# A change to a kernel

A Trainium2 kernel in Tile. Each change is traced through the code before it is run; then its result is given, and at the end why.

## The inputs

From the reference program:

~~~python
D_MODEL = 1024
BATCH = 1
SEQ = 512
DEPTH = 2
CHUNK = 64
N_A_LAYERS = DEPTH // 2
N_B_LAYERS = DEPTH - N_A_LAYERS
A_HEADS = 4
A_DV = D_MODEL // A_HEADS
A_DQK = A_DV // 2
A_QK_W = A_HEADS * A_DQK
A_V_W = A_HEADS * A_DV
A_PROJ = 2 * A_QK_W + 2 * A_V_W + 2 * A_HEADS
B_HEADS = 16
B_DH = D_MODEL // B_HEADS
B_KV_PROJ = 2 * D_MODEL + B_HEADS
Q_BLOCK = 128
D_FF = 4 * D_MODEL
EPS = 1e-6
kernel_name = "yoco_mlstm_fox_adaln_encoder"
_drawn_inputs = setup_inputs
def setup_inputs(seed: int = 0) -> dict:
    key = jax.random.key(seed)
    ks = jax.random.split(key, 17)
    f32 = jnp.float32
    nrm = lambda k, shape: jax.random.normal(k, shape, f32)
    d = D_MODEL
    return {
        "x": nrm(ks[0], (BATCH, SEQ, d)),
        "c": nrm(ks[1], (BATCH, d)),
        "ada_w": nrm(ks[2], (DEPTH, d, 6 * d)) * (0.5 * d ** -0.5),
        "ada_b": nrm(ks[3], (DEPTH, 6 * d)) * 0.02,
        "a_w_in": nrm(ks[4], (N_A_LAYERS, d, A_PROJ)) * d ** -0.5,
        "a_b_i": nrm(ks[5], (N_A_LAYERS, A_HEADS)) * 0.1,
        "a_b_f": jnp.linspace(3.0, 6.0, A_HEADS, dtype=f32)[None, :] + 0.1 * nrm(ks[6], (N_A_LAYERS, A_HEADS)),
        "a_head_gain": 1.0 + 0.02 * nrm(ks[7], (N_A_LAYERS, A_HEADS, A_DV)),
        "a_w_out": nrm(ks[8], (N_A_LAYERS, A_V_W, d)) * A_V_W ** -0.5,
        "kv_gain": 1.0 + 0.02 * nrm(ks[9], (d,)),
        "b_w_kv": nrm(ks[10], (d, B_KV_PROJ)) * d ** -0.5,
        "b_fg_bias": jnp.linspace(1.0, 5.0, B_HEADS, dtype=f32) + 0.1 * nrm(ks[11], (B_HEADS,)),
        "b_w_q": nrm(ks[12], (N_B_LAYERS, d, d)) * d ** -0.5,
        "b_w_out": nrm(ks[13], (N_B_LAYERS, d, d)) * d ** -0.5,
        "mlp_w1": nrm(ks[14], (DEPTH, d, D_FF)) * d ** -0.5,
        "mlp_w2": nrm(ks[15], (DEPTH, D_FF, d)) * D_FF ** -0.5,
        "final_gain": 1.0 + 0.02 * nrm(ks[16], (d,)),
    }
def setup_inputs(seed=0):
    import zlib
    import numpy as np
    out = dict(_drawn_inputs(seed))
    spreads = {}
    factors = {'a_b_i': 8.0, 'a_head_gain': 8.0, 'kv_gain': 8.0, 'final_gain': 2.857}
    for name, (base, spread) in spreads.items():
        noise = np.random.default_rng([zlib.crc32(name.encode()), seed]).standard_normal(out[name].shape)
        drawn = base * np.exp(spread * noise) if base else spread * noise
        out[name] = __import__('jax').numpy.asarray(drawn.astype(out[name].dtype))
    for name, factor in factors.items():
        out[name] = (out[name] * factor).astype(out[name].dtype)
    return out
~~~

## The kernel

This version passes the check below.

~~~python
from contextlib import ExitStack
import concourse.bass as bass
import concourse.tile as tile
from concourse import mybir
from concourse._compat import with_exitstack
from concourse.masks import make_identity
F32 = mybir.dt.float32
F32R = mybir.dt.float32r
BF16 = mybir.dt.bfloat16
AF = mybir.ActivationFunctionType
ALU = mybir.AluOpType
AX = mybir.AxisListType
P = 128
D = 1024
S = 512
NJ = D // P
NT = S // P
EPS = 1e-6
HA, DQK, DV = 4, 128, 256
HB, DH = 16, 64
QSCALE = DQK ** -0.5
KSCALE = DH ** -0.5
NEG = -1.0e30
GSLOT = 2 * (DV + 2)
FILL = [(2, 2, 2, 2)] * 6 + [(0, 1, 1, 1), (1, 1, 1, 0)]
MID = 5
RATES = (1.0, 1.0, 1.0, 2.8, 1.05)
C_ADAB, C_HG, C_KV, C_FG, C_C, C_GA, C_GB = 0, 96, 104, 112, 120, 128, 129
N_COLS = 130
SH1, SC1, G1, SH2, SC2, G2 = range(6)
FULL = slice(0, S)
HALF = [slice(0, 256), slice(256, 512)]
@with_exitstack
def tile_encoder(ctx: ExitStack, tc, x, cols, sel, adaw0, adaw, win, wga, woa, wkv, wgb, wq, wob, w1, w2, out):
    nc = tc.nc
    mm = nc.tensor.matmul
    act = nc.scalar.activation
    dve = nc.vector
    stt = nc.vector.scalar_tensor_tensor
    const = ctx.enter_context(tc.tile_pool(name="const", bufs=1))
    xp = ctx.enter_context(tc.tile_pool(name="xp", bufs=NJ))
    wrp = ctx.enter_context(tc.tile_pool(name="wrp", bufs=3))
    wlp = ctx.enter_context(tc.tile_pool(name="wlp", bufs=5))
    whp = ctx.enter_context(tc.tile_pool(name="whp", bufs=5))
    gp = ctx.enter_context(tc.tile_pool(name="gp", bufs=40))
    sm = ctx.enter_context(tc.tile_pool(name="sm", bufs=16))
    gw = ctx.enter_context(tc.tile_pool(name="gw", bufs=2))
    pp = ctx.enter_context(tc.tile_pool(name="pp", bufs=1, space=bass.MemoryType.PSUM))
    cnt = [0]
    def nm(s):
        cnt[0] += 1
        return f"{s}_{cnt[0]}"
    def slot(dt=F32, n=S, name="g", tag="g"):
        if tag == "g":
            return gp.tile([P, GSLOT], dt, name=nm(name), tag="g")[:, :n]
        return gp.tile([P, S], dt, name=nm(name), tag=tag, bufs=8)[:, :n]
    def temp(name="t"):
        return gp.tile([P, 256], F32, name=nm(name), tag="t", bufs=8)
    def small(n, name="s"):
        return sm.tile([P, 16], F32, name=nm(name), tag="s")[:, :n]
    turn = [0]
    def bank(name, tag):
        return pp.tile([P, S], F32, name=nm(name), tag=tag, bufs={"A": 4, "B": 3, "C": 1}[tag])
    def flip():
        turn[0] ^= 1
        return ("AAAA", "BBBC")[turn[0]]
    nc.scalar.preload_act_table_set("natural_log_exp_and_others")
    col = const.tile([P, N_COLS], F32, name="col")
    nc.sync.dma_start(col, cols)
    xt = [xp.tile([P, S], F32, name=f"x{j}", tag="x") for j in range(NJ)]
    def colv(i, n=1, p0=0, p1=P):
        return col[p0:p1, i:i + n]
    cond = const.tile([P, NJ], F32, name="cond")
    act(cond, colv(C_C, NJ), AF.Exp, scale=-1.0)
    dve.tensor_scalar(cond, cond, 1.0, None, ALU.add)
    dve.reciprocal(cond, cond)
    dve.tensor_tensor(cond, cond, colv(C_C, NJ), op=ALU.mult)
    condb = slot(n=32 * NJ, name="condb").rearrange("p (j o) -> p j o", o=32)
    dve.tensor_copy(condb, cond.rearrange("p (j o) -> p j o", o=1).broadcast_to([P, NJ, 32]))
    ident = const.tile([P, P], F32, name="ident")
    make_identity(nc, ident)
    identb = const.tile([P, P], BF16, name="identb")
    dve.tensor_copy(identb, ident)
    ones_d = const.tile([P, P], F32, name="ones_d")
    nc.gpsimd.memset(ones_d, 1.0 / D)
    ones32 = const.tile([P, 32], F32, name="ones32")
    nc.gpsimd.memset(ones32, 1.0)
    maskb = const.tile([P, P], BF16, name="maskb")
    nc.gpsimd.memset(maskb, 0.0)
    nc.gpsimd.affine_select(maskb, maskb, pattern=[[-1, P]], compare_op=ALU.is_ge, fill=NEG, base=0, channel_multiplier=1)
    eps = const.tile([P, 1], F32, name="eps")
    nc.gpsimd.memset(eps, EPS)
    one = const.tile([P, 1], F32, name="one")
    nc.gpsimd.memset(one, 1.0)
    mod = [const.tile([P, 48], F32, name=f"mod{l}") for l in range(2)]
    omsc = [const.tile([P, 16], F32, name=f"omsc{l}") for l in range(2)]
    def modc(l, v, j):
        return mod[l][:, 8 * v + j:8 * v + j + 1]
    def raw_unit(ap):
        r = wrp.tile([P, 2, S], F32, name=nm("raw"), tag="raw")
        nc.sync.dma_start(r.rearrange("p a b -> p (a b)"), ap)
        return r
    def split(dst_hi, dst_lo, src):
        nc.scalar.copy(dst_hi, src)
        dve.tensor_tensor(dst_lo, src, dst_hi.bitcast(F32), op=ALU.subtract)
    def unit(ap, quiet=False):
        r = raw_unit(ap)
        lo = wlp.tile([P, 2, S], F32R, name=nm("wlo"), tag="wlo")
        hi = whp.tile([P, 2, S], F32R, name=nm("whi"), tag="whi")
        split(hi, lo, r)
        if not quiet:
            tick()
        return hi, lo
    def ada_rows(ps, n=P):
        rows = slot(name="adarow")[0:n]
        nc.scalar.copy(rows, ps[0:n])
        return rows
    def ada_cols(rows, n=P):
        tp = bank("adaT", "C")
        for b in range(4):
            nc.tensor.transpose(tp[:, b * n:(b + 1) * n], rows[:, b * P:(b + 1) * P], ident[0:n, 0:n])
        return tp
    def ada_first(q):
        ps = bank("ada", "C")
        for kp in range(4):
            for kk in range(2):
                k = 2 * kp + kk
                c = 32 * (k % 4)
                u = slot(name="u", tag=("kt", "qt")[q % 2])
                nc.sync.dma_start(u, adaw0[q, kp, :, kk * S:kk * S + S])
                mm(ps[c:c + 32, :], condb[:, k, :], u, start=k < 4, stop=k >= 4)
        tp = ada_cols(ada_rows(ps))
        t = small(4, "adat")
        dve.tensor_reduce(t, tp.rearrange("p (b c) -> p b c", c=P)[:, :, 0:P:32], axis=AX.X, op=ALU.add)
        j = 2 * q
        dve.tensor_tensor(mod[0][:, j:j + 2], t[:, 0:2], colv(C_ADAB + j, 2), op=ALU.add)
        stt(omsc[0][:, j:j + 2], t[:, 2:4], 1.0, colv(C_ADAB + 8 + j, 2), op0=ALU.add, op1=ALU.add)
    fill = []
    def ada_dve(l, vs):
        acc, st = {}, {}
        ng = 2 * len(vs)
        n = 32 * ng
        def step(g, kp):
            if kp == 0:
                acc[g] = gp.tile([P, S], F32, name=nm("adaacc"), tag="acc", bufs=4)
            q = 2 * (6 * l + vs[0] - 2) + g
            for kk in range(2):
                k = 2 * kp + kk
                u = wrp.tile([P, S], F32, name=nm("araw"), tag="araw", bufs=2)
                nc.sync.dma_start(u, adaw[q // 4, q % 4, kp, :, kk * S:kk * S + S])
                if k == 0:
                    dve.tensor_scalar(acc[g], u, cond[:, k:k + 1], None, ALU.mult)
                else:
                    stt(acc[g], u, cond[:, k:k + 1], acc[g], op0=ALU.mult, op1=ALU.add)
        def rows():
            ps = bank("ada", "C")
            last = mm(ps[n - 32:n, :], ones32, acc[ng - 1], start=True, stop=True)
            with tc.issue_after(last.ins):
                for g in range(ng - 1):
                    mm(ps[32 * g:32 * g + 32, :], ones32, acc[g], start=True, stop=True)
            st["rows"] = ada_rows(ps, n)
        def finish():
            tp = ada_cols(st["rows"], n)
            o = 8 * vs[0]
            dve.tensor_tensor(
                mod[l][:, o:o + 4 * ng].rearrange("p (c b) -> p c b", b=4),
                tp[:, 0:4 * n].rearrange("p (b q) -> p q b", q=n)[:, 0:n:32, :],
                colv(C_ADAB + 48 * l + o, 4 * ng).rearrange("p (c b) -> p c b", b=4), op=ALU.add)
            for v in vs:
                if v in (SC1, SC2):
                    o = 8 * (v // 3)
                    dve.tensor_scalar(omsc[l][:, o:o + 8], mod[l][:, 8 * v:8 * v + 8], 1.0, None, ALU.add)
        for g in range(ng):
            for kp in range(4):
                fill.append((l, vs[0], lambda g=g, kp=kp: step(g, kp), False))
        fill.append((l, vs[0], rows, True))
        fill.append((l, vs[0], finish, True))
    rate = [0.0, 0.0]
    held = [""]
    def tick():
        rate[1] += rate[0]
        while rate[1] >= 1.0 and fill and not (fill[0][3] and "C" in held[0]):
            rate[1] -= 1.0
            fill.pop(0)[2]()
    def need(l, v):
        while fill and fill[0][:2] <= (l, v):
            fill.pop(0)[2]()
    def squares(js, sl, acc=None, add=None):
        new = temp if sl.stop - sl.start <= 256 else slot
        for j in js:
            sq = new(name="sq")
            act(sq, xt[j][:, sl], AF.Square)
            if acc is None:
                acc = sq
            else:
                (add or dve).tensor_tensor(acc, acc, sq, op=ALU.add)
        return acc
    def rstd(sl, accs, r=None):
        n = sl.stop - sl.start
        ps = bank("ms", "C")
        for i, acc in enumerate(accs):
            mm(ps[:, :n], ones_d, acc, start=i == 0, stop=i == len(accs) - 1)
        r = r if r is not None else (temp if n <= 256 else slot)(name="rstd")
        act(r, ps[:, :n], AF.Ln, bias=eps)
        act(r, r, AF.Exp, scale=-0.5)
        return r
    low = {}
    def squares_low():
        low["acc"] = squares(range(4), FULL, add=nc.gpsimd)
    def rstd_half(i, r=None, last=8):
        accs = [squares(range(4, last), HALF[i], low["acc"][:, HALF[i]])]
        if last < 8:
            accs.append(squares(range(last, 8), HALF[i]))
        return rstd(HALF[i], accs, r)
    def modulated(l, vsh, osc, r, sl, hi, lo, js=range(NJ)):
        n = sl.stop - sl.start
        new = temp if n <= 256 else slot
        for j in js:
            w = new(name="w")
            stt(w, xt[j][:, sl], omsc[l][:, osc + j:osc + j + 1], r, op0=ALU.mult, op1=ALU.mult)
            sh = modc(l, vsh, j)
            act(hi[j][:, sl], w, AF.Identity, bias=sh)
            stt(lo[j][:, sl], w, sh, hi[j][:, sl].bitcast(F32), op0=ALU.add, op1=ALU.subtract)
    def prod3(us, ps, k, m, sl, rhi, rlo):
        wh, wl = us[k // 2]
        kk = k % 2
        c = slice(m * P, (m + 1) * P)
        mm(ps[:, sl], wh[:, kk, c], rlo[k][:, sl], start=k == 0, stop=False)
        mm(ps[:, sl], wl[:, kk, c], rhi[k][:, sl], start=False, stop=False)
        mm(ps[:, sl], wh[:, kk, c], rhi[k][:, sl], start=False, stop=k == NJ - 1)
    def gemm_a(aps, rhi, rlo, evac, halves=False, tag=None, between=None, us=None, mid=None, pre=None):
        us = us or (pre["us"] if pre else [])
        def step(ps, k, m, sl):
            prod3(us, ps, k, m, sl, rhi, rlo)
        sl = HALF[0] if halves else FULL
        tg = tag or flip()
        if mid:
            tg = tg.replace("C", "A")
        held[0] = tg
        ps = [pre["ps"] if pre and m == 0 else bank("ga", tg[m]) for m in range(4)]
        for k in range(NJ):
            if mid and k == MID:
                mid()
            if len(us) <= k // 2:
                us.append(unit(aps[k // 2], mid is not None))
            for m in range(4):
                if not (pre and m == 0 and k < pre["k"]):
                    step(ps[m], k, m, sl)
        for m in range(4):
            evac(m, ps[m], sl)
        if between:
            between()
        if halves:
            sl = HALF[1]
            tg = tag or flip()
            if mid:
                tg = {"BBBC": "BBBA", "AAAA": "AAAB"}[tg]
            if between:
                for m in range(4):
                    p = bank("ga", tg[m])
                    for k in range(NJ):
                        step(p, k, m, sl)
                    evac(m, p, sl)
            else:
                ps = [bank("ga", tg[m]) for m in range(4)]
                for k in range(NJ):
                    for m in range(4):
                        step(ps[m], k, m, sl)
                for m in range(4):
                    evac(m, ps[m], sl)
    def gemm_b(aps, lhi, llo, evac, halves=False, tag=None, mid=None):
        tg = tag or flip()
        if mid:
            tg = tg.replace("C", "A")
        held[0] = tg
        us = []
        for ts in ((0, 1), (2, 3)) if halves else (range(NT),):
            ps = {t: bank("gb", tg[t]) for t in ts}
            for k in range(NJ):
                if mid and k == MID and ts[0] == 0:
                    mid()
                if len(us) <= k // 2:
                    us.append(unit(aps[k // 2]))
                wh, wl = us[k // 2]
                kk = k % 2
                for t in ts:
                    c = slice(t * P, (t + 1) * P)
                    mm(ps[t], lhi[k][:, c], wl[:, kk], start=k == 0, stop=False)
                    mm(ps[t], llo[k][:, c], wh[:, kk], start=False, stop=False)
                    mm(ps[t], lhi[k][:, c], wh[:, kk], start=False, stop=k == NJ - 1)
            for t in ts:
                evac(t, ps[t])
    def gate_weights(wg, groups):
        G = whp.tile([P, NJ, P], F32R, name=nm("G"), tag="whi")
        nc.gpsimd.memset(G.bitcast(F32), 0.0)
        n = wg.shape[2]
        gr = gw.tile([P, NJ, 16], F32, name=nm("gr"), tag="gr")[:, :, :n]
        nc.sync.dma_start(gr, wg)
        for (c0, c1, o) in groups:
            nc.scalar.copy(G[:, :, o:o + c1 - c0], gr[:, :, c0:c1])
            dve.tensor_tensor(G[:, :, 64 + o:64 + o + c1 - c0], gr[:, :, c0:c1],
                              G[:, :, o:o + c1 - c0].bitcast(F32), op=ALU.subtract)
        return G
    def gates(G, rhi, rlo):
        ps = bank("gate", "B")
        for k in range(NJ):
            mm(ps, G[:, k], rlo[k], start=k == 0, stop=False)
            mm(ps, G[:, k], rhi[k], start=False, stop=k == NJ - 1)
        lo = slot(name="glo")
        nc.scalar.copy(lo[0:64], ps[64:128])
        return ps, lo
    def neg_logf_cumsum(z, n):
        a = slot(name="az")[0:n]
        act(a, z, AF.Abs)
        act(a, a, AF.Exp, scale=-1.0)
        act(a, a, AF.Ln, bias=one[0:n])
        b = slot(name="bz")[0:n]
        act(b, z, AF.Relu, scale=-1.0)
        dve.tensor_tensor(a, a, b, op=ALU.add)
        G = slot(name="G")[0:n]
        on = slot(name="on")[0:n]
        dve.memset(on, 1.0)
        dve.tensor_tensor_scan(G, on, a, 0.0, op0=ALU.mult, op1=ALU.add)
        return G, on
    def out_proj(l, w, yh, yl, between, pre=None):
        for gi in range(2):
            def ev(m, ps, sl, gi=gi):
                j = 4 * gi + m
                stt(xt[j][:, sl], ps[:, sl], modc(l, G1, j), xt[j][:, sl], op0=ALU.mult, op1=ALU.add)
            gemm_a([w[gi, i] for i in range(4)], yh, yl, ev, halves=gi == 1, between=between if gi == 1 else None,
                   pre=None if gi else pre)
            if gi == 0:
                squares_low()
    def mlstm(l, hhi, hlo, G0, uq, between):
        qh, ql, kh, kl = [], [], [], []
        def ev_q(m, ps, sl):
            qh.append(slot(F32R, name="qh", tag="qt"))
            ql.append(slot(F32R, name="ql", tag="qt"))
            act(qh[m], ps, AF.Copy, scale=QSCALE)
            stt(ql[m], ps, QSCALE, qh[m].bitcast(F32), op0=ALU.mult, op1=ALU.subtract)
        def ev_k(m, ps, sl):
            kh.append(slot(F32R, name="kh", tag="kt"))
            kl.append(slot(F32R, name="kl", tag="kt"))
            split(kh[m], kl[m], ps)
        gemm_a([win[0, i] for i in range(4)], hhi, hlo, ev_q, tag="AAAA", us=uq)
        psg, glo = gates(G0, hhi, hlo)
        zz = slot(name="zz")
        stt(zz[0:64], psg[0:64], colv(C_GA, 1, 0, 64), glo[0:64], op0=ALU.add, op1=ALU.add)
        G, on = neg_logf_cumsum(zz[32:36], 4)
        pk = slot(name="pk")
        dve.memset(pk[0:64], 0.0)
        g = pk[0:4]
        dve.tensor_tensor(g, zz[0:4], G, op=ALU.add)
        M = slot(name="M")[0:4]
        dve.tensor_tensor_scan(M, on[0:4], g, 0.0, op0=ALU.mult, op1=ALU.max)
        e = slot(name="e")[0:4]
        dve.tensor_tensor(e, G, M, op=ALU.subtract)
        act(pk[32:36], e, AF.Exp)
        mr = slot(F32R, name="mr")
        dve.memset(mr[0:64].bitcast(F32), 0.0)
        nc.scalar.copy(mr[0:4], M)
        dve.tensor_tensor(mr[32:36], M, mr[0:4].bitcast(F32), op=ALU.subtract)
        tp = bank("gT", "C")
        for t in range(NT):
            nc.tensor.transpose(tp[:, t * 64:(t + 1) * 64], pk[0:64, t * P:(t + 1) * P], ident[0:64, 0:64])
        gc = const.tile([P, NT, 64], F32, name="gc")
        nc.scalar.copy(gc.rearrange("p t c -> p (t c)"), tp[:, :NT * 64])
        gemm_a([win[1, i] for i in range(4)], hhi, hlo, ev_k, tag="AAAA")
        rate[0] = RATES[1]
        vh, vl, sig = {}, {}, {}
        def ev_v(c):
            def f(t, ps):
                a = slot(F32R, GSLOT, name="vh").rearrange("p (h d) -> p h d", h=2)
                b = slot(F32R, GSLOT, name="vl").rearrange("p (h d) -> p h d", h=2)
                vh[t, c], vl[t, c] = a, b
                split(a[:, :, :DV], b[:, :, :DV], ps.rearrange("p (h d) -> p h d", h=2))
                for dst, val in ((a, 1.0), (b, 0.0)):
                    nc.gpsimd.affine_select(dst[:, :, DV:DV + 2], a[:, :, 0:2].bitcast(F32), pattern=[[0, 2], [0, 2]],
                                            compare_op=ALU.is_gt, fill=val, base=-1, channel_multiplier=0)
            return f
        def ev_o(c):
            def f(t, ps):
                a, s = slot(name="oa"), slot(name="os")
                act(a, ps, AF.Abs)
                dve.tensor_scalar(s, ps, 0.0, None, ALU.min)
                act(a, a, AF.Exp, scale=-1.0)
                act(a, a, AF.Ln, bias=one)
                dve.tensor_tensor(s, s, a, op=ALU.subtract)
                act(s, s, AF.Exp)
                sig[t, c] = s
            return f
        A = {}
        def scores(h):
            mb = bank("mb", "C")
            mm(mb, selr[:, h], mr[0:64], start=True, stop=True)
            for grp in ((0,), (1,), (2, 3)):
                ps = bank("sT", "B")
                W = slot(name="W")
                o = 0
                offs = []
                for j in grp:
                    n = S - j * P
                    ks = slice(j * P, (j + 1) * P)
                    q = slice(j * P, S)
                    mm(ps[:, o:o + n], kh[h][:, ks], ql[h][:, q], start=True, stop=False)
                    mm(ps[:, o:o + n], kl[h][:, ks], qh[h][:, q], start=False, stop=False)
                    mm(ps[:, o:o + n], kh[h][:, ks], qh[h][:, q], start=False, stop=True)
                    act(W[:, o:o + n], mb[:, q], AF.Exp, bias=gc[:, j, h:h + 1], scale=-1.0)
                    nc.gpsimd.affine_select(W[:, o:o + P], W[:, o:o + P], pattern=[[1, P]],
                                            compare_op=ALU.is_ge, fill=0.0, base=0, channel_multiplier=-1)
                    offs.append((j, o))
                    o += n
                dve.tensor_tensor(W[:, :o], ps[:, :o], W[:, :o], op=ALU.mult)
                ah, al = slot(F32R, name="ah"), slot(F32R, name="al")
                split(ah[:, :o], al[:, :o], W[:, :o])
                for j, oo in offs:
                    A[h, j] = (ah, al, oo)
        def mix(h):
            c, hh = h // 2, h % 2
            Dn = small(NT, "Dn")
            sq = small(NT, "ss")
            for i in range(NT):
                ps = bank("num", "B")
                n = DV + 2
                for j in range(i + 1):
                    ah, al, o = A[h, j]
                    b = slice(o + (i - j) * P, o + (i - j + 1) * P)
                    mm(ps[:, :n], ah[:, b], vl[j, c][:, hh], start=j == 0, stop=False)
                    mm(ps[:, :n], al[:, b], vh[j, c][:, hh], start=False, stop=False)
                    mm(ps[:, :n], ah[:, b], vh[j, c][:, hh], start=False, stop=j == i)
                d = slice(hh * DV, (hh + 1) * DV)
                junk = temp(name="junk")
                act(junk, ps[:, :DV], AF.Square, accum_out=sq[:, i:i + 1])
                act(Dn[:, i:i + 1], ps[:, DV:DV + 1], AF.Abs)
                dve.tensor_tensor(sig[i, c][:, d], ps[:, :DV], sig[i, c][:, d], op=ALU.mult)
            dve.tensor_tensor(Dn, Dn, gc[:, :, 32 + h], op=ALU.max)
            dve.reciprocal(Dn, Dn)
            dve.tensor_tensor(sq, sq, Dn, op=ALU.mult)
            dve.tensor_tensor(sq, sq, Dn, op=ALU.mult)
            act(sq, sq, AF.Ln, scale=1.0 / DV, bias=eps)
            act(sq, sq, AF.Exp, scale=-0.5)
            dve.tensor_tensor(sq, sq, Dn, op=ALU.mult)
            for i in range(NT):
                d = slice(hh * DV, (hh + 1) * DV)
                dve.tensor_scalar(sig[i, c][:, d], sig[i, c][:, d], sq[:, i:i + 1], None, ALU.mult)
        yh, yl = [None] * NJ, [None] * NJ
        def ytrans(h):
            for f in range(2 * h, 2 * h + 2):
                ps = bank("yT", "C")
                b = slice((f % 4) * P, (f % 4 + 1) * P)
                for i in range(NT):
                    nc.tensor.transpose(ps[:, i * P:(i + 1) * P], sig[i, h // 2][:, b], ident)
                gn = colv(C_HG + f)
                yh[f], yl[f] = slot(F32R, name="yh", tag="kt"), slot(F32R, name="yl", tag="qt")
                act(yh[f], ps, AF.Copy, scale=gn)
                stt(yl[f], ps, gn, yh[f].bitcast(F32), op0=ALU.mult, op1=ALU.subtract)
        def vg(c):
            gemm_b([win[2 + c, i] for i in range(4)], hhi, hlo, ev_v(c), tag="AAAA", halves=c == 1)
        def og(c):
            gemm_b([win[4 + c, i] for i in range(4)], hhi, hlo, ev_o(c), tag="AAAA")
        vg(0)
        scores(0)
        scores(1)
        og(0)
        mix(0)
        scores(2)
        mix(1)
        scores(3)
        og(1)
        ytrans(0)
        ytrans(1)
        vg(1)
        mix(2)
        mix(3)
        ytrans(2)
        ytrans(3)
        need(l, G1)
        rate[0] = RATES[2]
        out_proj(l, woa, yh, yl, between)
    def fox(l, khi, klo, rs, mid, between):
        V = {}
        def ev_v(c):
            def f(t, ps):
                V[t, c] = slot(name="V")
                nc.scalar.copy(V[t, c], ps)
            return f
        gemm_b([wkv[2, i] for i in range(4)], khi, klo, ev_v(0), halves=True, mid=mid)
        gemm_b([wkv[3, i] for i in range(4)], khi, klo, ev_v(1))
        psg, glo = gates(gate_weights(wgb, [(0, 16, 0)]), khi, klo)
        zz = slot(name="zz")
        stt(zz[0:16], psg[0:16], colv(C_GB, 1, 0, 16), glo[0:16], op0=ALU.add, op1=ALU.add)
        G, _ = neg_logf_cumsum(zz[0:16], 16)
        Gh, Gl = slot(F32R, name="Gh"), slot(F32R, name="Gl")
        split(Gh[0:16], Gl[0:16], G)
        oh, ol = [None] * NJ, [None] * NJ
        KF, K1, Q1 = {}, {}, {}
        def ev_k(c):
            def f(m, ps, sl):
                KF[4 * c + m] = slot(name="kf")
                nc.scalar.copy(KF[4 * c + m], ps)
            return f
        hhi, hlo = pairs("h")
        for sl, r in zip(HALF, rs):
            modulated(l, SH1, 0, r, sl, hhi, hlo)
        for c in range(2):
            gemm_a([wkv[c, i] for i in range(4)], khi, klo, ev_k(c))
        def halves(a):
            return slice(64 * a, 64 * a + 64), slice(64 - 64 * a, 128 - 64 * a)
        K2 = [[slot(F32R, name="k2", tag="kt") for _ in range(2)] for _ in range(2)]
        Q2 = [[slot(F32R, name="q2", tag="qt") for _ in range(2)] for _ in range(2)]
        for b in range(2):
            for a in range(2):
                oth = halves(a)[1]
                dve.memset(K2[b][a][oth].bitcast(F32), 0.0)
                dve.memset(Q2[b][a][oth].bitcast(F32), 1.0)
        def kprep(pr, a):
            own, oth = halves(a)
            h = 2 * pr + a
            k1, k2 = slot(F32R, name="k1", tag="kt"), K2[pr % 2][a]
            nc.scalar.copy(k1[own], KF[pr][own])
            nc.sync.dma_start(k1[oth].bitcast(F32), k1[own].bitcast(F32))
            nc.gpsimd.tensor_tensor(k2[own], KF[pr][own], k1[own].bitcast(F32), op=ALU.subtract)
            o = oth.start
            nc.sync.dma_start(k2[o:o + 1].bitcast(F32), Gh[h:h + 1].bitcast(F32))
            nc.sync.dma_start(k2[o + 1:o + 2].bitcast(F32), Gl[h:h + 1].bitcast(F32))
            K1[h] = k1
        def qproj(pr):
            st = {}
            def prod(k):
                if k == 0:
                    st["w"] = [w.rearrange("p a b -> p (a b)").rearrange("p (k m) -> p k m", m=P) for w in unit(wq[pr])]
                    st["ps"] = bank("q", "B" if pr == 1 else "C")
                wh, wl = st["w"]
                ps = st["ps"]
                mm(ps, wh[:, k], hlo[k], start=k == 0, stop=False)
                mm(ps, wl[:, k], hhi[k], start=False, stop=False)
                mm(ps, wh[:, k], hhi[k], start=False, stop=k == NJ - 1)
                if k == NJ - 1:
                    qh, ql = slot(F32R, name="qh"), slot(F32R, name="ql")
                    act(qh, ps, AF.Copy, scale=KSCALE)
                    stt(ql, ps, KSCALE, qh.bitcast(F32), op0=ALU.mult, op1=ALU.subtract)
                    for a in range(2):
                        own, oth = halves(a)
                        q1, q2 = slot(F32R, name="q1", tag="qt"), Q2[pr % 2][a]
                        for dst, src in ((q1[own], qh), (q1[oth], ql), (q2[own], qh)):
                            nc.sync.dma_start(dst.bitcast(F32), src[own].bitcast(F32))
                        Q1[2 * pr + a] = q1
            return [lambda k=k: prod(k) for k in range(NJ)]
        pre = {"us": []}
        def outp(k):
            if k == 0:
                pre["ps"] = bank("ga", "C")
            if k % 2 == 0:
                pre["us"].append(unit(wob[0, k // 2]))
            prod3(pre["us"], pre["ps"], k, 0, FULL, oh, ol)
            pre["k"] = k + 1
        LG, PT, OT = {}, {}, {}
        def logits(pr, i):
            n = (i + 1) * P
            ts = slice(i * P, n)
            for a in range(2):
                h = 2 * pr + a
                ps = bank("lg", "A")
                mm(ps[:, :n], Q1[h][:, ts], K1[h][:, :n], start=True, stop=False)
                mm(ps[:, :n], Q2[pr % 2][a][:, ts], K2[pr % 2][a][:, :n], start=False, stop=False)
                mm(ps[:, ts], identb, maskb, start=False, stop=True)
                LG[a, i] = ps
        def softmax(pr, i):
            n = (i + 1) * P
            out = []
            for a in range(2):
                mx, dn = small(1, "mx"), small(1, "dn")
                ps = LG[a, i]
                dve.tensor_reduce(mx, ps[:, :n], axis=AX.X, op=ALU.max, negate=True)
                p = temp(name="p")[:, :n] if n <= 256 else slot(name="p", n=n)
                act(p, ps[:, :n], AF.Exp, bias=mx, accum_out=dn)
                dve.reciprocal(dn, dn)
                dve.tensor_scalar(p, p, dn, None, ALU.mult)
                out.append(p)
            return out
        def transposed(pr, i, p):
            n = (i + 1) * P
            for a in range(2):
                tp = bank("pT", "B")
                for j in range(i + 1):
                    nc.tensor.transpose(tp[:, j * P:(j + 1) * P], p[a][:, j * P:(j + 1) * P], ident)
                t = temp(name="pt") if n <= 256 else slot(name="pt")
                if a:
                    nc.scalar.copy(t[:, :n], tp[:, :n])
                else:
                    dve.tensor_copy(t[:, :n], tp[:, :n])
                PT[pr, i, a] = t
        def weighted(pr, i):
            if i == 0:
                OT[pr] = bank("oT", "B")
            oT = OT[pr]
            ts = slice(i * P, (i + 1) * P)
            for j in range(i + 1):
                for a in range(2):
                    h = 2 * pr + a
                    c = (h % 8) * DH
                    mm(oT[64 * a:64 * a + 64, ts], V[j, h // 8][:, c:c + DH], PT[pr, i, a][:, j * P:(j + 1) * P],
                       start=j == 0, stop=j == i)
            if i == NT - 1:
                oh[pr], ol[pr] = slot(F32R, name="oh"), slot(F32R, name="ol")
                split(oh[pr], ol[pr], oT)
        for pr in range(2):
            for a in range(2):
                kprep(pr, a)
        queue = [f for pr in range(NJ) for f in qproj(pr)]
        for _ in range(NJ):
            queue.pop(0)()
        steps = [(pr, i) for pr in range(NJ) for i in range(NT)]
        logits(*steps[0])
        logits(*steps[1])
        for _ in range(NJ):
            queue.pop(0)()
        queue += [lambda k=k: outp(k) for k in range(6)]
        ready = softmax(*steps[0])
        for n, (pr, i) in enumerate(steps):
            p = ready
            if n + 2 < len(steps):
                logits(*steps[n + 2])
            if n + 1 < len(steps):
                ready = softmax(*steps[n + 1])
            transposed(pr, i, p)
            if n:
                weighted(*steps[n - 1])
            for _ in range(FILL[pr][i]):
                queue.pop(0)()
            if i >= 2 and pr + 2 < NJ:
                kprep(pr + 2, i - 2)
        weighted(*steps[-1])
        out_proj(l, wob, oh, ol, between, pre)
    def mlp(l, hhi, hlo, mid, between):
        for c in range(4):
            uh, ul = [], []
            def ev1(m, ps, sl):
                r = temp(name="r") if sl.stop - sl.start <= 256 else slot(name="r")
                act(r, ps[:, sl], AF.Relu)
                dve.tensor_tensor(r, r, r, op=ALU.mult)
                split(cu[m][0][:, sl], cu[m][1][:, sl], r)
            for gi in range(2):
                tg = ("kt", "qt")[gi] if c % 2 == 0 else "g"
                cu = [(slot(F32R, name="uh", tag=tg), slot(F32R, name="ul", tag=tg)) for _ in range(4)]
                uh += [a for a, _ in cu]
                ul += [b for _, b in cu]
                gemm_a([w1[l, 2 * c + gi, i] for i in range(4)], hhi, hlo, ev1, halves=c == 0 and gi == 0, mid=mid if c == 0 and gi == 0 else None)
            need(l, G2)
            rate[0] = RATES[4]
            for gi in range(2):
                def ev2(m, ps, sl, gi=gi):
                    j = 4 * gi + m
                    stt(xt[j][:, sl], ps[:, sl], modc(l, G2, j), xt[j][:, sl], op0=ALU.mult, op1=ALU.add)
                gemm_a([w2[l, c, gi, i] for i in range(4)], uh, ul, ev2, halves=c == 3 and gi == 1, between=between if c == 3 and gi == 1 else None)
                if c == 3 and gi == 0:
                    squares_low()
    def pairs(name):
        return ([slot(F32R, name=name + "h") for _ in range(NJ)], [slot(F32R, name=name + "l") for _ in range(NJ)])
    hhi, hlo = pairs("h")
    uq = []
    for j in range(NJ):
        nc.sync.dma_start(xt[j], x[:, j])
    r0 = rstd(FULL, [squares(range(7), FULL), squares((7,), FULL)])
    for q in range(4):
        ada_first(q)
        if q == 1:
            G0 = gate_weights(wga, [(0, 4, 0), (4, 8, 32)])
        uq.append(unit(win[0, q]))
        modulated(0, SH1, 0, r0, FULL, hhi, hlo, js=(2 * q, 2 * q + 1))
    selr = slot(F32R, name="selr")[0:64].rearrange("p (h m) -> p h m", h=HA)
    seld = slot(name="seld")[0:64]
    nc.sync.dma_start(seld, sel)
    nc.scalar.copy(selr.rearrange("p h m -> p (h m)"), seld)
    for l, vs in ((0, (G1, SH2)), (0, (SC2,)), (0, (G2,)), (1, (SH1, SC1)), (1, (G1, SH2)), (1, (SC2, G2))):
        ada_dve(l, vs)
    rate[0] = RATES[0]
    def norm2(l):
        t = {}
        def half(i):
            if i == 0:
                need(l, SC2)
                t["h"] = pairs("h")
            modulated(l, SH2, 8, rstd_half(i), HALF[i], *t["h"])
        return t, half
    t, half = norm2(0)
    mlstm(0, hhi, hlo, G0, uq, lambda: half(0))
    rate[0] = RATES[3]
    rs = []
    kv = []
    def kvnorm(i):
        if i == 0:
            kv.append([slot(F32R, name="kvh", tag="kt") for _ in range(NJ)])
            kv.append([slot(F32R, name="kvl", tag="qt") for _ in range(NJ)])
        sl = HALF[i]
        r = slot(name="rs", n=256)
        rs.append(rstd_half(i, r))
        for j in range(NJ):
            w = temp(name="w")
            stt(w, xt[j][:, sl], colv(C_KV + j), r, op0=ALU.mult, op1=ALU.mult)
            split(kv[0][j][:, sl], kv[1][j][:, sl], w)
    mlp(0, *t["h"], lambda: half(1), lambda: kvnorm(0))
    need(1, G2)
    t, half2 = norm2(1)
    fox(1, *kv, rs, lambda: kvnorm(1), lambda: half2(0))
    def final(i):
        sl = HALF[i]
        ws = [slot(name="o") for _ in range(4)]
        def gain(js):
            for j in js:
                act(ws[j // 2][:, 256 * (j % 2):256 * (j % 2) + 256], xt[j][:, sl], AF.Copy, scale=colv(C_FG + j))
        gain(range(7))
        rf = rstd_half(i, last=7 if i else 8)
        gain((7,))
        for jp in range(4):
            for e in range(2):
                o = ws[jp][:, 256 * e:256 * e + 256]
                (nc.gpsimd if jp == 3 else dve).tensor_tensor(o, o, rf, op=ALU.mult)
            (nc.sync, nc.scalar)[jp % 2].dma_start(out[:, 2 * jp:2 * jp + 2, sl], ws[jp].rearrange("p (e n) -> p e n", e=2))
    mlp(1, *t["h"], lambda: half2(1), lambda: final(0))
    final(1)
def _units(w):
    import numpy as np
    k, n = w.shape
    a = w.reshape(k // 256, 2, P, n // S, S).transpose(3, 0, 2, 1, 4)
    return np.ascontiguousarray(a).reshape(n // S, k // 256, P, 2 * S)
def _cols(v):
    import numpy as np
    return np.ascontiguousarray(np.asarray(v).reshape(-1, P).T)
def kernel(x, c, ada_w, ada_b, a_w_in, a_b_i, a_b_f, a_head_gain, a_w_out,
           kv_gain, b_w_kv, b_fg_bias, b_w_q, b_w_out, mlp_w1, mlp_w2, final_gain):
    import numpy as np
    import concourse.bacc as _bacc
    import concourse.tile as _tile
    from concourse import mybir as _mybir
    from concourse.bass_utils import run_bass_kernel_spmd as _run
    n = np.asarray
    x, ada_w, ada_b, a_w_in, a_w_out = n(x), n(ada_w), n(ada_b), n(a_w_in), n(a_w_out)
    b_w_kv, b_w_q, b_w_out, mlp_w1, mlp_w2 = n(b_w_kv), n(b_w_q), n(b_w_out), n(mlp_w1), n(mlp_w2)
    f32 = np.float32
    gcols = np.zeros((P, 2), f32)
    gcols[0:4, 0] = n(a_b_i)[0]
    gcols[32:36, 0] = n(a_b_f)[0]
    gcols[0:16, 1] = n(b_fg_bias)
    cols = np.concatenate([_cols(ada_b[0]), _cols(ada_b[1]), _cols(n(a_head_gain)[0].reshape(-1)), _cols(kv_gain),
                           _cols(final_gain), _cols(n(c)[0]), gcols], axis=1)
    sel = np.zeros((64, HA, P), f32)
    for h in range(HA):
        sel[h, h] = 1.0
        sel[32 + h, h] = 1.0
    def gate_w(w):
        return np.ascontiguousarray(w.reshape(NJ, P, -1).transpose(1, 0, 2))
    arrays = {
        "x": np.ascontiguousarray(x[0].T.reshape(NJ, P, S).transpose(1, 0, 2)),
        "cols": np.ascontiguousarray(cols),
        "sel": sel.reshape(64, HA * P),
        "adaw0": _units(ada_w[0][:, :2048].reshape(D, 2, 4, 256).transpose(0, 2, 1, 3).reshape(D, 2048)),
        "adaw": np.concatenate([_units(ada_w[0][:, 2048:]), _units(ada_w[1])]).reshape(5, 4, 4, P, 2 * S),
        "win": _units(a_w_in[0][:, :3072]),
        "wga": gate_w(a_w_in[0][:, 3072:]),
        "woa": _units(a_w_out[0]),
        "wkv": _units(b_w_kv[:, :2048]),
        "wgb": gate_w(b_w_kv[:, 2048:]),
        "wq": np.ascontiguousarray(b_w_q[0].reshape(NJ, P, NJ, P).transpose(2, 1, 0, 3)).reshape(NJ, P, NJ * P),
        "wob": _units(b_w_out[0]),
        "w1": np.stack([_units(mlp_w1[l]) for l in range(2)]),
        "w2": np.stack([np.stack([_units(mlp_w2[l][1024 * i:1024 * (i + 1)]) for i in range(4)]) for l in range(2)]),
    }
    nc = _bacc.Bacc("TRN2", target_bir_lowering=False, num_devices=1)
    args, feed = [], {}
    for name, a in arrays.items():
        feed[f"in_{name}_dram"] = a
        args.append(nc.dram_tensor(f"in_{name}_dram", a.shape, _mybir.dt.from_np(a.dtype), kind="ExternalInput").ap())
    args.append(nc.dram_tensor("out_0_dram", (P, NJ, S), _mybir.dt.float32, kind="ExternalOutput").ap())
    with _tile.TileContext(nc) as tc:
        tile_encoder(tc, *args)
    r = _run(nc, [feed], core_ids=[0])
    got = np.asarray(r.results[0]["out_0_dram"])
    return np.ascontiguousarray(got.transpose(1, 0, 2).reshape(D, S).T).reshape(1, S, D)
~~~

## The check

Each version is built for the chip and then run in the instruction-level simulator with its race detector on. The run must end, and the outputs must be finite and agree with the reference within bounds. A version can fail by a data race, a semaphore race, a deadlock, NaN or inf, wrong values, a read of memory that it has not written, or a refusal by the build. The simulator fills memory that was never written with NaN and refuses most reads of bytes that still belong to an earlier tile. Tile gives a tile its slot at its first write; tiles of one tag take their slots in the order in which the code first writes them, while other ready work may be reordered; a deadlock over slots is found when the kernel is built.

## Change 1, to the kernel above

~~~diff
--- before.py
+++ after.py
@@ -6,7 +6,6 @@
 from concourse.masks import make_identity
 F32 = mybir.dt.float32
 F32R = mybir.dt.float32r
-BF16 = mybir.dt.bfloat16
 AF = mybir.ActivationFunctionType
 ALU = mybir.AluOpType
 AX = mybir.AxisListType
@@ -20,7 +19,7 @@
 HB, DH = 16, 64
 QSCALE = DQK ** -0.5
 KSCALE = DH ** -0.5
-NEG = -1.0e30
+POS = 1.0e30
 GSLOT = 2 * (DV + 2)
 FILL = [(2, 2, 2, 2)] * 6 + [(0, 1, 1, 1), (1, 1, 1, 0)]
 MID = 5
@@ -42,7 +41,7 @@
     wrp = ctx.enter_context(tc.tile_pool(name="wrp", bufs=3))
     wlp = ctx.enter_context(tc.tile_pool(name="wlp", bufs=5))
     whp = ctx.enter_context(tc.tile_pool(name="whp", bufs=5))
-    gp = ctx.enter_context(tc.tile_pool(name="gp", bufs=40))
+    gp = ctx.enter_context(tc.tile_pool(name="gp", bufs=39))
     sm = ctx.enter_context(tc.tile_pool(name="sm", bufs=16))
     gw = ctx.enter_context(tc.tile_pool(name="gw", bufs=2))
     pp = ctx.enter_context(tc.tile_pool(name="pp", bufs=1, space=bass.MemoryType.PSUM))
@@ -79,15 +78,13 @@
     dve.tensor_copy(condb, cond.rearrange("p (j o) -> p j o", o=1).broadcast_to([P, NJ, 32]))
     ident = const.tile([P, P], F32, name="ident")
     make_identity(nc, ident)
-    identb = const.tile([P, P], BF16, name="identb")
-    dve.tensor_copy(identb, ident)
     ones_d = const.tile([P, P], F32, name="ones_d")
     nc.gpsimd.memset(ones_d, 1.0 / D)
     ones32 = const.tile([P, 32], F32, name="ones32")
     nc.gpsimd.memset(ones32, 1.0)
-    maskb = const.tile([P, P], BF16, name="maskb")
-    nc.gpsimd.memset(maskb, 0.0)
-    nc.gpsimd.affine_select(maskb, maskb, pattern=[[-1, P]], compare_op=ALU.is_ge, fill=NEG, base=0, channel_multiplier=1)
+    mask = const.tile([P, S], F32, name="mask")
+    nc.gpsimd.memset(mask, 0.0)
+    nc.gpsimd.affine_select(mask[:, S - P:], mask[:, S - P:], pattern=[[-1, P]], compare_op=ALU.is_ge, fill=POS, base=0, channel_multiplier=1)
     eps = const.tile([P, 1], F32, name="eps")
     nc.gpsimd.memset(eps, EPS)
     one = const.tile([P, 1], F32, name="one")
@@ -512,7 +509,7 @@
             for a in range(2):
                 oth = halves(a)[1]
                 dve.memset(K2[b][a][oth].bitcast(F32), 0.0)
-                dve.memset(Q2[b][a][oth].bitcast(F32), 1.0)
+                dve.memset(Q2[b][a][oth].bitcast(F32), -1.0)
         def kprep(pr, a):
             own, oth = halves(a)
             h = 2 * pr + a
@@ -537,8 +534,8 @@
                 mm(ps, wh[:, k], hhi[k], start=False, stop=k == NJ - 1)
                 if k == NJ - 1:
                     qh, ql = slot(F32R, name="qh"), slot(F32R, name="ql")
-                    act(qh, ps, AF.Copy, scale=KSCALE)
-                    stt(ql, ps, KSCALE, qh.bitcast(F32), op0=ALU.mult, op1=ALU.subtract)
+                    act(qh, ps, AF.Copy, scale=-KSCALE)
+                    stt(ql, ps, -KSCALE, qh.bitcast(F32), op0=ALU.mult, op1=ALU.subtract)
                     for a in range(2):
                         own, oth = halves(a)
                         q1, q2 = slot(F32R, name="q1", tag="qt"), Q2[pr % 2][a]
@@ -562,44 +559,46 @@
                 h = 2 * pr + a
                 ps = bank("lg", "A")
                 mm(ps[:, :n], Q1[h][:, ts], K1[h][:, :n], start=True, stop=False)
-                mm(ps[:, :n], Q2[pr % 2][a][:, ts], K2[pr % 2][a][:, :n], start=False, stop=False)
-                mm(ps[:, ts], identb, maskb, start=False, stop=True)
+                mm(ps[:, :n], Q2[pr % 2][a][:, ts], K2[pr % 2][a][:, :n], start=False, stop=True)
                 LG[a, i] = ps
         def softmax(pr, i):
             n = (i + 1) * P
             out = []
             for a in range(2):
                 mx, dn = small(1, "mx"), small(1, "dn")
-                ps = LG[a, i]
-                dve.tensor_reduce(mx, ps[:, :n], axis=AX.X, op=ALU.max, negate=True)
                 p = temp(name="p")[:, :n] if n <= 256 else slot(name="p", n=n)
-                act(p, ps[:, :n], AF.Exp, bias=mx, accum_out=dn)
+                dve.tensor_tensor_reduce(p, LG[a, i][:, :n], mask[:, S - n:], 1.0, POS, ALU.add, ALU.min, mx)
+                act(p, p, AF.Exp, bias=mx, scale=-1.0, accum_out=dn)
                 dve.reciprocal(dn, dn)
                 dve.tensor_scalar(p, p, dn, None, ALU.mult)
                 out.append(p)
             return out
         def transposed(pr, i, p):
-            n = (i + 1) * P
+            e = slice(i % 2 * P, i % 2 * P + P)
             for a in range(2):
                 tp = bank("pT", "B")
                 for j in range(i + 1):
                     nc.tensor.transpose(tp[:, j * P:(j + 1) * P], p[a][:, j * P:(j + 1) * P], ident)
-                t = temp(name="pt") if n <= 256 else slot(name="pt")
-                if a:
-                    nc.scalar.copy(t[:, :n], tp[:, :n])
-                else:
-                    dve.tensor_copy(t[:, :n], tp[:, :n])
-                PT[pr, i, a] = t
+                if i % 2 == 0:
+                    PT[pr, a] = [(gp if i else wrp).tile([P, S], F32, name=nm("pt"), tag="acc" if i else "araw", bufs=4 if i else 2)
+                                 .rearrange("p (j q) -> p j q", j=2) for _ in range(i // 2 + 1)]
+                for jp, t in enumerate(PT[pr, a]):
+                    js = slice(2 * jp, min(2 * jp + 2, i + 1))
+                    src = tp[:, js.start * P:js.stop * P].rearrange("p (j q) -> p j q", q=P)
+                    if a:
+                        nc.scalar.copy(t[:, 0:js.stop - js.start, e], src)
+                    else:
+                        dve.tensor_copy(t[:, 0:js.stop - js.start, e], src)
         def weighted(pr, i):
-            if i == 0:
+            if i == 1:
                 OT[pr] = bank("oT", "B")
             oT = OT[pr]
-            ts = slice(i * P, (i + 1) * P)
             for j in range(i + 1):
+                q0 = P * max(j - i + 1, 0)
                 for a in range(2):
                     h = 2 * pr + a
                     c = (h % 8) * DH
-                    mm(oT[64 * a:64 * a + 64, ts], V[j, h // 8][:, c:c + DH], PT[pr, i, a][:, j * P:(j + 1) * P],
+                    mm(oT[64 * a:64 * a + 64, (i - 1) * P + q0:(i + 1) * P], V[j, h // 8][:, c:c + DH], PT[pr, a][j // 2][:, j % 2, q0:],
                        start=j == 0, stop=j == i)
             if i == NT - 1:
                 oh[pr], ol[pr] = slot(F32R, name="oh"), slot(F32R, name="ol")
@@ -624,7 +623,7 @@
             if n + 1 < len(steps):
                 ready = softmax(*steps[n + 1])
             transposed(pr, i, p)
-            if n:
+            if n and not i % 2:
                 weighted(*steps[n - 1])
             for _ in range(FILL[pr][i]):
                 queue.pop(0)()
~~~

### Trace

1. The diff, in order.
 - `BF16` is dropped; `NEG` becomes `POS = 1.0e30`.
 - Pool `gp` goes from `bufs=40` to `bufs=39`. This is the default count for tag "g"; tags "kt", "qt", "t" and "acc" pass their own counts.
 - `identb` and `maskb` are removed; `mask` [128, 512] F32 is added.
 - The ones rows of `Q2` become -1.0.
 - `qh`/`ql` are scaled by `-KSCALE`.
 - `logits` loses the mask matmul, and the second matmul now carries `stop=True`.
 - `softmax` uses `tensor_tensor_reduce` (add, then min into `mx`), then Exp with `scale=-1.0`, in place on `p`.
 - `transposed` writes `PT[pr, a]`, a list of [128, 2, 256] views on tags "araw" (wrp, 2) and "acc" (gp, 4).
 - `weighted` covers two query blocks and takes its bank at i = 1.
 - The loop calls `weighted` only at even i.

2. Names and space. The printed text uses `BF16`, `NEG`, `identb` and `maskb` only in the removed lines. Per partition, `mask` adds 2048 bytes, `identb` and `maskb` free 512, and one "g" slot frees at least 516 * 4 = 2064. The total shrinks, so space closes.

3. Does one slot fewer in "g" still suffice? The crowded stretch of `mlstm` is counted after `scores(1)`, with every tile whose last read lies later.
 - `hhi`, `hlo`: 16, read by `og(0)`, `og(1)` and `vg(1)`.
 - `vh`, `vl` for c = 0: four t values times two, 8, read by `mix(0)` and `mix(1)`.
 - `selr`: 1, read by `mm(mb, selr[:, h], mr[0:64], ...)` through `scores(3)`.
 - `mr`: 1, likewise.
 - `A` of heads 0 and 1: three groups of `ah`, `al` each, 12.
 The sum is 38. `condb`, `zz`, `pk`, `G`, `on`, `M`, `e`, `glo`, `seld` and each `W` have had their last read before this point.

4. `og(0)` follows. Its evacuation starts `a, s = slot(name="oa"), slot(name="os")`. The first writes are `act(a, ps, AF.Abs)` and `dve.tensor_scalar(s, ps, 0.0, ...)`. `oa` stays live until `dve.tensor_tensor(s, s, a, op=ALU.subtract)`, which needs `s`. So t = 0 needs two slots together: 38 + 2 = 40.

5. How does the old code, with 40, get past t = 1, where `os` would be the 41st? After t = 0, `sig[0, 0]` exists and `oa` is free. `mix(0)` has three "B" banks for `num` at i = 0, 1, 2. The i = 0 bank is emptied by the multiply into `sig[0, 0]`, and i = 3 then takes it. Its matmuls are the last readers of `A[0, 0..3]`, which returns six slots. So 40 is consistent with a build that ends: other ready work may be reordered, so `mix(0)` moves while `og(0)` waits.

6. The same stretch with 39. `oa` of t = 0 takes slot 39. `os` of t = 0 finds none. Can anything release one?
 - `A` of head 0: every group is read at i = 3 (j runs 0 to 3), so all six wait for the fourth `num` bank. Banks i = 0, 1, 2 hold all three "B" slots, and the first is freed only after `dve.tensor_tensor(sig[i, c][:, d], ps[:, :DV], sig[i, c][:, d], ...)`, which reads the missing `os`.
 - `A` of head 1 and `vh`/`vl`: read by `mix(1)`, whose `num` banks come later in tag "B".
 - `selr`, `mr`: read by `scores(2)` and `scores(3)`, whose `sT` banks come after `num` in "B".
 - `hhi`, `hlo`: read by `og(1)` and `vg(1)`, whose "A" banks come after the four that `og(0)` holds until its evacuation.
 - `oa` itself: waits for `os`.
 Every holder waits on the slot it withholds. Order within a tag is code order, so `os` cannot move ahead of `scores(1)`, nor `scores(1)` behind it.

7. Is 38 overstated? The views `[0:64]` and `[:, :n]` are slices of a full [128, GSLOT] tile, so `selr` and `mr` each cost one slot. The q and k tiles are on "qt" and "kt", and `junk` on "t", so none is counted. `vh` and `vl` pass no tag, so they are on "g". The count stands, and the cycle closes on the slots.

8. Mask and sign. `mask[:, S - n:]` puts the triangular 128 columns over the last block of the row's n columns. POS is placed where the key index exceeds the query index. Logits are negated by the query scale and by -1.0 against `Gh`/`Gl`; min gives minus the row maximum, and Exp of -(p) + `mx` gives the shifted softmax. `tensor_tensor_reduce` has one PSUM input and one SBUF input, which meets the Trainium skill's limit of one PSUM tensor input per VectorE instruction. Its argument order has no declaration on the page.

9. PSUM in `weighted`. For i = 3, j = 0 clears the written bits of the whole bank on its two quadrants, but the Trainium skill states that the data stay, so columns 0 to 255 survive. Ranges: i = 1 gives j = 0 columns 0:256 and j = 1 columns 128:256; i = 3 gives 256:512 for j = 0 to 2 and 384:512 for j = 3. These are right.

10. Which `PT` does `weighted(pr, 1)` read? It runs at the step i = 2, after `transposed(pr, 2, p)`. There `i % 2 == 0` rebinds `PT[pr, a]` to two new "acc" tiles, with columns 0:128 written by `e`. `weighted(pr, 1)` then reads `PT[pr, a][0][:, 0, 0:]`, columns 0:256 of j = 0. Columns 128:256 are written only at i = 3. The "araw" tiles of i = 0 and 1 are never read. This is a certain read of unwritten bytes, but it needs a simulator run.

11. Weighing. Two faults are certain. The "g" shortage in `mlstm` is a cycle over slots, found when the kernel is built and earlier in the program. The rebound `PT` would be refused only in simulation. The forecast is that the build reports a deadlock over the 39 slots at the first `os` of `og(0)`; if the count had one slot to spare, the unwritten read of step 10 would follow.

Verdict before the run: it deadlocks (chance of passing: 2 in 100).

### Result

The version deadlocked.

~~~text
DeadlockException: Deadlock detected!
Tile araw_360_1677 (needed by I-1678, InstDMACopy from kernel.py::147) is waiting for a slot of tag 'araw' of pool 'wrp' (bufs=2); all of that tag's slots are held by araw_355_1653, araw_356_1656.
Tile adaacc_354_1652 (needed by I-1655, InstTensorScalarPtr from kernel.py::149) is waiting for a slot of tag 'acc' of pool 'gp' (bufs=4); all of that tag's slots are held by adaacc_131_563, adaacc_164_728, adaacc_223_995, adaacc_302_1388.
Tile os_242_1135 (needed by I-1137, InstTensorScalarPtr from kernel.py::382) is waiting for a slot of tag 'g' of pool 'gp' (bufs=39); all of that tag's slots are held by ah_193_909, ah_197_921, ah_201_938, ah_206_952, ah_210_964, ah_214_981, al_194_910, al_198_922, al_202_939, al_207_953, al_211_965, al_215_982, hh_2_122, hh_3_123, hh_4_124, hh_5_125, hh_6_126, hh_7_127, hh_8_128, hh_9_129, hl_10_130, hl_11_131, hl_12_132, hl_13_133, hl_14_134, hl_15_135, hl_16_136, hl_17_137, mr_122_542, oa_241_1134, selr_98_382, vh_182_867, vh_184_875, vh_186_883, vh_188_891, vl_183_868, vl_185_876, vl_187_8 [cut]
Tile whi_349_1625 (needed by I-1626, InstTensorCopy from kernel.py::101) is waiting for a slot of tag 'whi' of pool 'whp' (bufs=5); all of that tag's slots are held by whi_301_1385, whi_307_1422, whi_312_1458, whi_317_1494, whi_344_1600.
Tile num_257_1201 (needed by I-1202, InstMatmult from kernel.py::425) is waiting for a slot of tag 'B' of pool 'pp' (bufs=3); all of that tag's slots are held by num_251_1168, num_253_1176, num_255_1187.
Tile mb_282_1335 (needed by I-1336, InstMatmult from kernel.py::392) is waiting for a slot of tag 'C' of pool 'pp' (bufs=1); all of that tag's slots are held by mb_259_1229.
Tile gb_295_1378 (needed by I-1395, InstMatmult from kernel.py::285) is waiting for a slot of tag 'A' of pool 'pp' (bufs=4); all of that tag's slots are held by gb_216_985, gb_217_986, gb_218_987, gb_219_988.
[cut]
~~~

## Trying a fix

Steps 4 to 6 found the reported cycle: 'g' (bufs=39) holds the 38 tiles plus `oa_241_1134`, so `os_242_1135` waits. The holder line is cut. Step 10's rebound `PT[pr, a]` is the second fault. Supply 40 slots, a per-pair key, and room for `mask`.

~~~diff
--- before.py
+++ after.py
@@ -42,5 +42,5 @@
     wlp = ctx.enter_context(tc.tile_pool(name="wlp", bufs=5))
     whp = ctx.enter_context(tc.tile_pool(name="whp", bufs=5))
-    gp = ctx.enter_context(tc.tile_pool(name="gp", bufs=39))
+    gp = ctx.enter_context(tc.tile_pool(name="gp", bufs=40))
     sm = ctx.enter_context(tc.tile_pool(name="sm", bufs=16))
     gw = ctx.enter_context(tc.tile_pool(name="gw", bufs=2))
@@ -83,7 +83,4 @@
     ones32 = const.tile([P, 32], F32, name="ones32")
     nc.gpsimd.memset(ones32, 1.0)
-    mask = const.tile([P, S], F32, name="mask")
-    nc.gpsimd.memset(mask, 0.0)
-    nc.gpsimd.affine_select(mask[:, S - P:], mask[:, S - P:], pattern=[[-1, P]], compare_op=ALU.is_ge, fill=POS, base=0, channel_multiplier=1)
     eps = const.tile([P, 1], F32, name="eps")
     nc.gpsimd.memset(eps, EPS)
@@ -553,4 +550,7 @@
             pre["k"] = k + 1
         LG, PT, OT = {}, {}, {}
+        mask = slot(name="mask")
+        nc.gpsimd.memset(mask, 0.0)
+        nc.gpsimd.affine_select(mask[:, S - P:], mask[:, S - P:], pattern=[[-1, P]], compare_op=ALU.is_ge, fill=POS, base=0, channel_multiplier=1)
         def logits(pr, i):
             n = (i + 1) * P
@@ -581,7 +581,7 @@
                     nc.tensor.transpose(tp[:, j * P:(j + 1) * P], p[a][:, j * P:(j + 1) * P], ident)
                 if i % 2 == 0:
-                    PT[pr, a] = [(gp if i else wrp).tile([P, S], F32, name=nm("pt"), tag="acc" if i else "araw", bufs=4 if i else 2)
+                    PT[pr, i // 2, a] = [(gp if i else wrp).tile([P, S], F32, name=nm("pt"), tag="acc" if i else "araw", bufs=4 if i else 2)
                                  .rearrange("p (j q) -> p j q", j=2) for _ in range(i // 2 + 1)]
-                for jp, t in enumerate(PT[pr, a]):
+                for jp, t in enumerate(PT[pr, i // 2, a]):
                     js = slice(2 * jp, min(2 * jp + 2, i + 1))
                     src = tp[:, js.start * P:js.stop * P].rearrange("p (j q) -> p j q", q=P)
@@ -599,5 +599,5 @@
                     h = 2 * pr + a
                     c = (h % 8) * DH
-                    mm(oT[64 * a:64 * a + 64, (i - 1) * P + q0:(i + 1) * P], V[j, h // 8][:, c:c + DH], PT[pr, a][j // 2][:, j % 2, q0:],
+                    mm(oT[64 * a:64 * a + 64, (i - 1) * P + q0:(i + 1) * P], V[j, h // 8][:, c:c + DH], PT[pr, i // 2, a][j // 2][:, j % 2, q0:],
                        start=j == 0, stop=j == i)
             if i == NT - 1:
~~~

With 40 slots `os` gets its place. `mask` becomes a "g" tile of `fox`, so the space total stays below the passing kernel's. The key `i // 2` keeps the "araw" pair for `weighted(pr, 1)`. The risk is "g" near pr = 5: 16 + 8 + 2 + 1 + 10 + 1 = 38, plus two `p`. The next two `p` wait only for transposes into "B", so no cycle is expected. The unproved `tensor_tensor_reduce` weighs as well. Chance of passing: 80 in 100.

The patched version passed the check.

The pass bears out that the patched version has no cycle over "g" slots; it was not run on a chip. The patch cures the fault for the check. It gives up the saving of the fortieth slot, and `mask` now holds one "g" slot in `fox` instead of constant space. Keeping the mask a constant of its own was the other place; whether that fits beside 40 slots was not tried. The `i // 2` key and the moved `mask` were not tested alone.

## Why change 1 failed

Tag "g" takes the pool's default count, so the change took a slot from every user of it. The rule is that a build ends only if some holder's last use can run without the tile that is waiting; in `og(0)` none can. Before the change the fortieth slot protected these lines, because it let `os` be written.

The second fault, which step 10 found in the code, has its own rule: a Python name or dictionary entry that is rebound before the deferred reader is written out hands that reader the new, partly written tile. Before the change `PT[pr, i, a]` had a key for each query block.

On a chip. The build stops while the instructions are being ordered, so no program exists and nothing reaches a chip.

The trace in hindsight. The forecast was right, and steps 3, 4 and 6 decided it. One reason in step 6 is wrong, though its conclusion stands: `selr` and `mr` are read by the matmul into `mb` on tag "C", which needs no `sT` bank. `mb_259` of `scores(2)` already has its slot, and it is held until the `W` tiles, which come after `os` in tag "g", are written; `mb_282` of `scores(3)` waits for it.

Step 8 left open the argument order of `tensor_tensor_reduce`; the patched version keeps that line, so the simulator pass settles it for that check. Step 5 rested on an inference about reordering, which the passing base, with 40, supports. The second fault, that of step 10, never showed in a run: the build stopped before it, and the patched version no longer has it.

To carry over. When a change lowers the slot count of a shared tag, count the live tiles at the fullest point and ask whether the next tile's own chain must run before any holder is released.
